# A change to a kernel

A Trainium2 kernel in raw Bass. Each change is traced through the code before it is run; then its result is given, and at the end why.

## The inputs

From the reference program:

~~~python
D_MODEL = 1024
BATCH = 1
SEQ = 512
DEPTH = 2
DEC_BATCH = 8
DEC_SEQ = 8
PAST_LEN = 4096
PAGE_SIZE = 128
N_AB = (DEPTH + 1) // 2
N_C = DEPTH // 2
D_A = D_MODEL // 2
POOL_WINDOWS = (2, 4, 8, 16)
N_POOL_GROUPS = len(POOL_WINDOWS)
POOL_GROUP = D_A // N_POOL_GROUPS
POOL_BUF = max(POOL_WINDOWS) - 1
D_B = D_MODEL // 2
CONV_K = 31
CONV_BUF = CONV_K - 1
D_C = D_MODEL
H_C = 8
CHUNK = 128
D_FF = 2816
FFN_K = 3
FFN_BUF = FFN_K - 1
EPS = 1e-6
kernel_name = "pool_conv_sgu_hybrid_step"
_drawn_inputs = setup_inputs
def setup_inputs(seed: int = 0) -> dict:
    key = jax.random.key(seed)
    ks = jax.random.split(key, 32)
    f32 = jnp.float32
    def nrm(k, shape, scale):
        return jax.random.normal(k, shape, f32) * scale
    return {
        "x_prompt": nrm(ks[0], (BATCH, SEQ, D_MODEL), 1.0),
        "x_sample": nrm(ks[1], (DEC_BATCH, DEC_SEQ, D_MODEL), 1.0),
        "state_pool": nrm(ks[2], (N_AB, DEC_BATCH, POOL_BUF, D_A), 1.0),
        "state_conv": nrm(ks[3], (N_AB, DEC_BATCH, CONV_BUF, D_B), 0.5),
        "state_ffn": nrm(ks[4], (DEPTH, DEC_BATCH, FFN_BUF, 2 * D_FF), 1.0),
        "mix_norm": 1.0 + nrm(ks[5], (DEPTH, D_MODEL), 0.02),
        "w_in_ab": nrm(ks[6], (N_AB, D_MODEL, D_A + 2 * D_B), D_MODEL ** -0.5),
        "pool_w": nrm(ks[7], (N_AB, N_POOL_GROUPS, POOL_GROUP, POOL_GROUP), POOL_GROUP ** -0.5),
        "pool_scale": 0.5 + nrm(ks[8], (N_AB, D_A), 0.05),
        "conv_w": nrm(ks[9], (N_AB, CONV_K, D_B), CONV_K ** -0.5),
        "conv_b": nrm(ks[10], (N_AB, D_B), 0.02),
        "conv_norm_g": 1.0 + nrm(ks[11], (N_AB, D_B), 0.02),
        "conv_norm_b": nrm(ks[12], (N_AB, D_B), 0.02),
        "w_out_ab": nrm(ks[13], (N_AB, D_A + D_B, D_MODEL), (D_A + D_B) ** -0.5),
        "w_in_c": nrm(ks[14], (N_C, D_MODEL, 2 * D_C), D_MODEL ** -0.5),
        "sgu_norm_g": 1.0 + nrm(ks[15], (N_C, D_C), 0.02),
        "sgu_norm_b": nrm(ks[16], (N_C, D_C), 0.02),
        "sgu_w": nrm(ks[17], (N_C, H_C, CHUNK, CHUNK), 0.5 * CHUNK ** -0.5),
        "sgu_bias": 1.0 + nrm(ks[18], (N_C, H_C, CHUNK), 0.1),
        "w_out_c": nrm(ks[19], (N_C, D_C, D_MODEL), D_C ** -0.5),
        "ffn_norm": 1.0 + nrm(ks[20], (DEPTH, D_MODEL), 0.02),
        "w_up": nrm(ks[21], (DEPTH, D_MODEL, 2 * D_FF), D_MODEL ** -0.5),
        "ffn_conv_w": nrm(ks[22], (DEPTH, FFN_K, 2 * D_FF), FFN_K ** -0.5),
        "ffn_conv_b": nrm(ks[23], (DEPTH, 2 * D_FF), 0.02),
        "w_down": nrm(ks[24], (DEPTH, D_FF, D_MODEL), D_FF ** -0.5),
        "final_norm": 1.0 + nrm(ks[25], (D_MODEL,), 0.02),
    }
def setup_inputs(seed=0):
    import zlib
    import numpy as np
    out = dict(_drawn_inputs(seed))
    spreads = {}
    factors = {'conv_b': 3.019,
     'conv_norm_g': 5.11,
     'conv_norm_b': 6.106,
     'sgu_norm_g': 23.207,
     'sgu_norm_b': 23.243,
     'ffn_conv_b': 3.2,
     'final_norm': 22.058,
     'pool_scale': 4.872,
     'ffn_norm': 2.768,
     'sgu_bias': 3.212}
    for name, (base, spread) in spreads.items():
        noise = np.random.default_rng([zlib.crc32(name.encode()), seed]).standard_normal(out[name].shape)
        drawn = base * np.exp(spread * noise) if base else spread * noise
        out[name] = __import__('jax').numpy.asarray(drawn.astype(out[name].dtype))
    for name, factor in factors.items():
        out[name] = (out[name] * factor).astype(out[name].dtype)
    return out
~~~

## The kernel

This version passes the check below. Parts that the changes do not touch are left out, as marked.

~~~python
from contextlib import ExitStack
import concourse.bass as bass
from concourse import mybir
F32 = mybir.dt.float32
F32R = mybir.dt.float32r
ALU = mybir.AluOpType
ACT = mybir.ActivationFunctionType
P = 128
PSUM_BANK = 512
WINDOWS = (2, 4, 8, 16)
def hybrid_trunk(nc, x_prompt, x_sample, state_pool, state_conv, state_ffn, mix_norm, w_in_ab, pool_w,
                 pool_scale, conv_w, conv_b, conv_norm_g, conv_norm_b, w_out_ab, w_in_c, sgu_norm_g,
# ... lines 13 to 15 left out
    _, PR, D = x_prompt.shape
    NS, DS, _ = x_sample.shape
    SM = NS * DS
    T = PR + SM
    HALF = T // 2
    KD = D // P
    DH = D // 2
    KH = DH // P
    DF = w_down.shape[1]
    KF = DF // P
    GROUPS = ((0, 8), (8, 8), (16, KF - 16))
    PB = state_pool.shape[2]
    CB = state_conv.shape[2]
    TAPS = CB + 1
# ... lines 30 to 33 left out
    CH = PR // P
    EPS = 1e-6
    RT = CH + 1
    U_IN0 = 0
    N_IN0 = 3 * KH
# ... lines 39 to 47 left out
    POOL_ORDER = tuple(reversed(range(KH)))
    PAIR_UNIT = (0, 2, 4, 8)
    POOL_UNIT = (6, 7, 10, 11)
    IN0 = [None] * N_IN0
# ... lines 52 to 54 left out
        IN0[u] = g
# ... lines 56 to 67 left out
    rows0 = [("mix_norm", mix_norm, 2 * KD), ("ffn_norm", ffn_norm, 2 * KD), ("final_norm", final_norm, KD),
# ... lines 69 to 71 left out
    at = 0
    for name, _, n in rows0:
        PC[name] = at
        at += n
    NP0 = at
# ... lines 77 to 79 left out
    NPAR = PC["ffn_conv_b"] + 2 * 2 * KF
    FBLK = 2 * 2 * KF
    GL = CB + PR + NS * (CB + DS)
# ... lines 83 to 85 left out
    flat = lambda ap: ap.rearrange("l (t p) -> (l t) p", p=P) if len(ap.shape) == 2 else ap.rearrange("(t p) -> t p", p=P)
    wblocks = lambda w: w.rearrange("(k p) n -> p k n", p=P)
    xp_rows = x_prompt.rearrange("b (r p) d -> p (b r) d", p=P)
    xs_rows = x_sample.rearrange("s t d -> (s t) d")
    yp_rows = y_prompt.rearrange("b (r p) d -> p (b r) d", p=P)
    ys_rows = y_sample.rearrange("s t d -> (s t) d")
    with ExitStack() as ctx:
        def sb(name, shape, dt=F32):
            return ctx.enter_context(nc.sbuf_tensor(name, shape, dt))
        def sem(name):
            return ctx.enter_context(nc.semaphore(name))
        ctx.enter_context(nc.allow_non_contiguous_dma(reason="small state rows"))
        X = sb("residual", [P, KD, T])
        xh = sb("x_hi", [P, KD, T], F32R)
        xl = sb("x_lo", [P, KD, T], F32R)
# ... lines 101 to 105 left out
        par = sb("params", [P, NPAR])
        state_T = sb("ffn_state_T", [P, 2, NS * FB, 2 * KF])
        ident = sb("ident", [P, P])
        ones = sb("ones", [P, P])
        rstd = sb("rstd", [P, T])
        sq = sb("squares", [P, 2, T])
        sqacc = sb("squares_sum", [P, T])
        poolw = sb("pool_w_sb", [P, KH, P])
# ... lines 114 to 118 left out
        arena = sb("arena", [P, ARENA])
# ... lines 120 to 129 left out
        x_rows = cut(0, RT, D)
        conv_o = cut(0, KH, T)
        ag = cut(KH * T, 4, T)
        X1 = RT * D
        par_rows = cut(X1, 6, P)
        pool_rows = cut(X1 + 6 * P, DH)
        conv_rows = cut(X1 + 6 * P + DH, 2, DH)
        pool_tmp = [cut(2 * KH * T, XL), cut(2 * KH * T + XL, XL)]
        D0 = 2 * KH * T + 2 * XL + 2
        d_t = [cut(D0, T), cut(D0 + T, T), sq[:, 0, :], sq[:, 1, :]]
# ... lines 140 to 143 left out
        new_x = sqacc[:, 0:KH * SM].rearrange("p (a b) -> p a b", a=KH)
        new_glu = sqacc[:, KH * SM:2 * KH * SM].rearrange("p (a b) -> p a b", a=KH)
        out_rows0 = [ag[:, 0, 0:DH], ag[:, 1, 0:DH], pool_tmp[0][:, 0:DH], pool_tmp[1][:, 0:DH]]
        state_rows = cut(XA0 + KH * XL, 2 * NS * FB * 2 * KF // P, P)
# ... lines 148 to 150 left out
        stash = cut(F0, (FB + NS * FB), 2 * KF)
        stash_rows = cut(F0 + (FB + NS * FB) * 2 * KF, 7, P)
        F1 = F0 + (FB + NS * FB) * 2 * KF + 7 * P
        xg = cut(F1, 2, T)
        y_rows = cut(F1 + 2 * T, RT, D)
        V = cut(0, KD, T)
        U = cut(KD * T, KD, T)
        gate_w_rows = cut(KD * T, KD, P)
        v_rows = [cut(2 * KD * T + i * RT * P, RT, P) for i in range(2)]
        G0 = 2 * KD * T + 2 * RT * P
        gate_w_T = cut(G0, KD, P)
        gate_b = cut(G0 + KD * P, KD, P)
        rstd_v = cut(G0 + 2 * KD * P, T)
        block_w = state_T[0:SM, 0, :, :].rearrange("p a b -> p (a b)")[:, 0:KD * SM].rearrange("p (h i) -> p h i", h=KD)
        PS = ctx.enter_context(nc.psum_tensor("psum", [P, 8, PSUM_BANK], F32))
        acc = lambda slot: PS[:, 2 * slot:2 * slot + 2, 0:HALF]
        S0, S1, M0, M1 = 4, 5, 6, 7
# ... lines 168 to 173 stand in the diff
        hi_ready, lo_ready, unit_done, acc_free = sem("w_hi_ready"), sem("w_lo_ready"), sem("unit_done"), sem("acc_free")
        const_ready, ident_ready, corr_ready = sem("const_ready"), sem("ident_ready"), sem("corr_ready")
        p0_T, p0_ready, xs_ready, xT = sem("p0_T"), sem("p0_ready"), sem("xs_ready"), sem("x_T")
        setup_T, setup_ready = sem("setup_T"), sem("setup_ready")
        x_ready, xh_ready, xl_ready = sem("x_ready"), sem("xh_ready"), sem("xl_ready")
        sq_ready, sq_added = sem("sq_ready"), sem("sq_added")
        var_mm, std_ready, rinv_ready, diag_ready = sem("var_mm"), sem("std_ready"), sem("rinv_ready"), sem("diag_ready")
        bc_mm, rstd_ready = sem("bc_mm"), sem("rstd_ready")
        sig_ready, glu_ready = sem("sig_ready"), sem("glu_ready")
        conv_step, pads_zero = sem("conv_step"), sem("pads_zero")
        tap_w_ready, conv_mm, conv_whole = sem("tap_w_ready"), sem("conv_mm"), sem("conv_whole")
        new_packed = sem("new_packed")
        win_step, d_ready = sem("win_step"), sem("d_ready")
        pool_mm, hh_ready, h_lo_ready = sem("pool_mm"), sem("hh_ready"), sem("h_lo_ready")
        ya_read, ya_hi, ya_ready = sem("ya_read"), sem("ya_hi"), sem("ya_ready")
        mean_mm, cent_ready = sem("mean_mm"), sem("cent_ready")
        csq_ready, csq_used = sem("csq_ready"), sem("csq_used")
        cn_ready, cs_ready = sem("cn_ready"), sem("cs_ready")
        so_T, so_rows, st_out = sem("state_out_T"), sem("state_out_rows"), sem("st_out")
        fs_T, fs_ready = sem("ffn_state_T_mm"), sem("ffn_state_ready")
        tap0_ready, tap1_ready, tap_ready = sem("tap0_ready"), sem("tap1_ready"), sem("tap_ready")
        silu_ready, h_ready, pad_ready, stash_ready = sem("silu_ready"), sem("h_ready"), sem("pad_ready"), sem("stash_ready")
        stash_T, stash_rows_ready, st_ffn = sem("stash_T"), sem("stash_rows_ready"), sem("st_ffn")
        gw_T, gw_copied, gw_ready = sem("gate_w_T_mm"), sem("gate_w_copied"), sem("gate_w_ready")
        bw_zero, bw_ready = sem("block_w_zero"), sem("block_w_ready")
        vsum = sem("vsum")
        vsq_ready, vsq_added = sem("vsq_ready"), sem("vsq_added")
        vn_ready, va_ready, v_T = sem("vn_ready"), sem("va_ready"), sem("v_T")
        vrow_ready, st_v, z_mm, zb_ready = sem("vrow_ready"), [sem("st_v0"), sem("st_v1")], sem("z_mm"), sem("zb_ready")
        uz_ready = sem("uz_ready")
        y_row_done = sem("y_row_done")
        xg_ready, y_T, yrow_ready, y_scaled, st_y = sem("xg_ready"), sem("y_T"), sem("yrow_ready"), sem("y_scaled"), sem("st_y")
        st_state = sem("st_state")
        block = ctx.enter_context(nc.Block())
        def sums(r):
            return r if r < 2 else r - 1
        def pcol(name, i):
            if isinstance(i, int):
                return par[:, PC[name] + i:PC[name] + i + 1]
# ... lines 213 to 222 stand in the diff
                sp.dma_start(w_raw[slot][:, 0:nk * P].rearrange("p (k n) -> p k n", k=nk), src)\
                    .then_inc(raw_ready[slot], 16)
            def col(w, t):
                v = wblocks(w)
                return v[:, :, t * P:(t + 1) * P] if isinstance(t, int) else v[:, :, bass.ds(t * P, P)]
            def load_rows(u0, n, w, t0=0):
# ... lines 229 to 240 stand in the diff
            sp.wait_ge(so_T, 2)
            sp.dma_start(state_rows, state_ffn.rearrange("l s r (t p) -> (l s r t) p", p=P)
                         .rearrange("(b q) p -> q b p", q=P)).then_inc(ld_fs, 16)
            load_rows(U_OUT0 + KD + 4, 4, w_out_ab[0, DH:D], 4)
            for layer in range(2):
                if layer == 1:
                    load_rows(U_IN1, KD, w_in_c[0], KD)
                    load_rows(U_IN1 + KD, KD, w_in_c[0])
                    load_rows(U_OUT1, KD, w_out_c[0])
                for (t0, n), ub in zip(GROUPS, U_GROUP):
                    u0 = U_FFN[layer] + ub
                    with sp.Fori(0, n) as i:
                        for j in range(2):
                            load(j, i * 2 + (u0 + j), col(w_up[layer], i + (t0 + j * KF)), KD)
                    load_rows(u0 + 2 * n, KD, w_down[layer, t0 * P:(t0 + n) * P])
            for n, r in enumerate((0, 2, CH)):
                sp.wait_ge(y_row_done, n + 1)
                if r < CH:
                    sp.dma_start(yp_rows[:, r, :], y_rows[:, r, :]).then_inc(st_y, 16)
                else:
                    sp.dma_start(ys_rows, y_rows[P - SM:P, CH, :]).then_inc(st_y, 16)
            sp.wait_ge(st_state, 16 * 2)
            sp.wait_ge(st_out, 16 * 4)
            sp.wait_ge(st_ffn, 16 * 6)
            sp.wait_ge(st_v[0], 16 * KD)
            sp.wait_ge(st_v[1], 16 * KD)
            sp.wait_ge(st_y, 16 * RT)
        @block.tensor
        def _(pe):
            def products(q, k, r_at, nk, rh, rl, first, final):
                for n, (w, r) in enumerate(((w_hi, rh), (w_hi, rl), (w_lo, rh))):
                    for half in range(2):
                        last = nc.tensor.matmul(PS[:, 2 * (q % 2) + half, 0:HALF], w[q][:, k * P:(k + 1) * P],
                                                r[:, r_at, half * HALF:(half + 1) * HALF],
                                                start=(first and n == 0), stop=(final and n == 2))
                return last
            def weights(u):
                pe.wait_ge(lo_ready, u + 1)
                if not isinstance(u, int) or u >= 2:
                    pe.wait_ge(acc_free, u - 1)
            def unit(q, u, nk, rh, rl, ready=None, base=0, middle=None, r0=0, order=None):
                weights(u)
                order = order or range(nk)
                for at, k in enumerate(order):
                    if ready is not None:
                        pe.wait_ge(ready, base + at + 1)
                    last = products(q, k, r0 + k, nk, rh, rl, at == 0, at == nk - 1)
                    if middle is not None and at == nk // 2:
                        middle()
                last.then_inc(unit_done, 1)
            def two_units(u, nk, rh, rl, ready, base):
                for q in range(2):
                    weights(u + q)
                    for k in range(nk - 1):
                        if q == 0:
                            pe.wait_ge(ready, base + k + 1)
                        products((u + q) % 4, k, k, nk, rh, rl, k == 0, False)
                pe.wait_ge(ready, base + nk)
                for q in range(2):
                    products((u + q) % 4, nk - 1, nk - 1, nk, rh, rl, False, True).then_inc(unit_done, 1)
            def row_sums(src, first=True, final=True):
                for r in range(RT):
                    lo = r * P if r < CH else T - P
                    last = nc.tensor.matmul(PS[:, S0, r:r + 1], src[:, lo:lo + P], ones[:, 0:1],
                                            start=(first and r == 0), stop=(final and r == RT - 1),
                                            skip_group_check=True)
                return last
            def spread(r):
                pe.wait_ge(diag_ready, r + 1)
                nc.tensor.matmul(PS[:, M0, 0:PR], ones[:, :], diag[:, 0:CH, :], start=True, stop=True)
                nc.tensor.matmul(PS[:, M1, 0:SM], ones[:, :], diag[:, CH, P - SM:P], start=True, stop=True)\
                    .then_inc(bc_mm, 1)
# ... lines 313 to 359 stand in the diff
                    pe.wait_ge(conv_whole, c)
                for n in range(PE_TAPS):
                    k = V_TAPS + n
                    pe.wait_ge(tap_w_ready, PE_TAPS * c + n + 1)
                    nc.tensor.matmul(PS[:, S0, 0:PR], tap_w[:, n, :], glu[:, c, k:k + PR],
                                     start=(n == 0), stop=(n == PE_TAPS - 1))
                    last = nc.tensor.matmul(PS[:, S1, 0:SM], tap_w[:, n, :],
                                            smp(glu[:, c, CB + PR:GL], CB + DS)[:, :, k:k + DS],
                                            start=(n == 0), stop=(n == PE_TAPS - 1))
                last.then_inc(conv_mm, 1)
            def pool_map(n):
# ... lines 371 to 377 stand in the diff
                    last = nc.tensor.matmul(PS[:, M0 + half, 0:HALF], poolw[:, POOL_ORDER[n], :],
                                            d_t[n][:, half * HALF:(half + 1) * HALF], start=True, stop=True)
                last.then_inc(pool_mm, 1)
            def conv_mean(c):
                for half in range(2):
                    last = nc.tensor.matmul(PS[:, M0 + half, 0:HALF], ones[:, :],
                                            conv_o[:, c, half * HALF:(half + 1) * HALF],
                                            start=(c == 0), stop=(c == KH - 1))
                return last
            def in_units(*us):
                for u in us:
                    unit(u % 4, U_IN0 + u, KD, xh, xl)
# ... lines 390 to 406 left out
            def ya_unit(m):
                unit(m % 4, U_OUT0 + m, KH, hh, hl, ya_ready if m == 0 else None, 0, order=POOL_ORDER)
# ... lines 409 to 421 left out
            for g in range(KH):
                last = nc.tensor.transpose(PS[0:SM, M1, g * P:(g + 1) * P], new_x[:, g, :], ident[:, :])
            last.then_inc(so_T, 1)
# ... lines 425 to 433 left out
            pe.wait_ge(rstd_ready, 2)
# ... lines 435 to 437 left out
            for c in range(KH):
                last = nc.tensor.transpose(PS[0:SM, M1, c * P:(c + 1) * P], new_glu[:, c, :], ident[:, :])
            last.then_inc(so_T, 1)
# ... lines 441 to 445 left out
            for b in range(nb):
                bank, c = (M0, M1, S1)[b // 4], b % 4
                last = nc.tensor.transpose(PS[:, bank, c * P:(c + 1) * P], state_rows[:, b, :], ident[:, :])
            last.then_inc(fs_T, 1)
# ... lines 450 to 455 left out
            def ffn(layer):
                n = 2 * layer + 1
                r = (2, 5)[layer]
                for g, ((t0, nt), ub) in enumerate(zip(GROUPS, U_GROUP)):
                    u0 = U_FFN[layer] + ub
                    last_group = g == len(GROUPS) - 1
                    if g == 0:
                        unit(0, u0, KD, xh, xl, xl_ready, KD * n)
                        norm_sums(n, r)
                        def middle():
# ... lines 466 to 478 left out
                    if last_group:
                        pe.wait_ge(stash_ready, 2 * 2 * KF * (layer + 1))
                        flat_stash = stash.rearrange("p a b -> p (a b)")
                        at = 0
                        for b in range(7):
                            n_ = FB * 2 * KF if b == 0 else min(P, (FB + NS * FB) * 2 * KF - at)
                            last = nc.tensor.transpose(PS[0:n_, (M0, M1)[b // 4], (b % 4) * P:(b % 4 + 1) * P],
                                                       flat_stash[:, at:at + n_], ident[:, :])
                            at += n_
                        last.then_inc(stash_T, 1)
# ... lines 489 to 493 left out
            def out_rows(j, m):
# ... lines 495 to 501 left out
                nc.tensor.transpose(PS[:, M1, 0:P], xg[:, j, T - P:T], ident[:, :]).then_inc(y_T, 1)
# ... lines 503 to 510 left out
            pe.wait_ge(rstd_ready, 4)
            for h in range(KD):
                last = nc.tensor.transpose(PS[:, M0 + h // 4, (h % 4) * P:(h % 4 + 1) * P], gate_w_rows[:, h, :],
                                           ident[:, :])
            last.then_inc(gw_T, 1)
# ... lines 516 to 518 left out
            def v_turn(m):
                pe.wait_ge(va_ready, m + 1)
                if m == 0:
                    pe.wait_ge(rstd_ready, 5)
# ... lines 523 to 526 left out
                nc.tensor.transpose(PS[0:SM, M1, 0:P], V[:, m, PR:T], ident[:, :]).then_inc(v_T, 1)
            def gate(m):
                pe.wait_ge(vrow_ready, 2 * m + 2)
                if m == 0:
                    pe.wait_ge(gw_ready, 1)
                    pe.wait_ge(bw_ready, 16 * NS)
# ... lines 533 to 541 left out
            unit(0, u0, KD, xh, xl)
            pe.wait_ge(vsum, KD - 1)
            for half in range(2):
                last = nc.tensor.matmul(PS[:, S0 + half, 0:HALF], ones[:, :], sq[:, 0, half * HALF:(half + 1) * HALF],
                                        start=True, stop=True)
            last.then_inc(mean_mm, 1)
            unit(1, u0 + 1, KD, xh, xl)
            unit(2, u0 + 2, KD, xh, xl)
# ... lines 550 to 552 left out
            unit(3, u0 + 3, KD, xh, xl, middle=lambda: spread(4))
            unit(0, u0 + 4, KD, xh, xl)
            v_turn(0)
            unit(1, u0 + 5, KD, xh, xl)
            v_turn(1)
            gate(0)
            unit(2, u0 + 6, KD, xh, xl)
            v_turn(2)
            gate(1)
            unit(3, u0 + 7, KD, xh, xl)
# ... lines 563 to 567 left out
            unit(2, U_OUT1 + 2, KD, hh, hl)
            unit(3, U_OUT1 + 3, KD, hh, hl)
            plain_units(U_OUT1 + 4, KD, hh, hl, KD - 4)
            ffn(1)
            ud = N_UNITS - KD
            nt = GROUPS[-1][1]
            for m in range(2, KD):
                out_rows(m % 2, m - 2)
                unit(m % 4, ud + m, nt, hh, hl)
            out_rows(0, KD - 2)
            out_rows(1, KD - 1)
# ... lines 579 to 598 stand in the diff
                    act.wait_ge(unit_done, u - 3)
                nc.scalar.activation(w_hi[slot][:, 0:nk * P], w_raw[slot % 2][:, 0:nk * P], ACT.Copy).then_inc(hi_ready, 1)
            def split_n(u):
                if u < N_UNITS:
                    split(u % 4, u, u // 2, tiles_of(u))
            def norm_in(n, m, r, gname, gi):
                gain_hi(n, m, gname, gi)
                square(n, m, r)
            def gain_hi(n, m, gname, gi):
                act.wait_ge(*((x_ready, m + 1) if n == 0 else (acc_free, X_FINAL[n] + m + 1)))
                nc.scalar.activation(xh[:, m, :], X[:, m, :], ACT.Identity, bias=0.0,
                                     scale=pcol(gname, gi)).then_inc(xh_ready, 1)
            def square(n, m, r):
# ... lines 612 to 617 left out
                dst = sqacc[:, :] if m == 0 else sq[:, m % 2, :]
                nc.scalar.activation(dst, X[:, m, :], ACT.Square).then_inc(sq_ready, 1)
            def root(r, width):
                act.wait_ge(var_mm, sums(r + 1))
                nc.scalar.activation(std[:, :], PS[:, S0, 0:RT], ACT.Sqrt, bias=eps[:, 0:1],
                                     scale=1.0 / width).then_inc(std_ready, 1)
            def take_rstd(r, dst):
                act.wait_ge(bc_mm, r + 1)
# ... lines 626 to 647 stand in the diff
                    smp(PS[:, S1, c * NS * PB:(c + 1) * NS * PB], PB), ACT.Copy)
            last.then_inc(setup_ready, 1)
            for b in range(2):
                act.wait_ge(setup_T, 3 + b)
                for c in range(KH):
                    last = nc.scalar.activation(
# ... lines 654 to 662 stand in the diff
                else:
                    act.wait_ge(setup_ready, 1)
                for n in range(PE_TAPS):
                    nc.scalar.activation(tap_w[:, n, :], ident[:, :], ACT.Copy,
                                         scale=pcol("conv_w", (V_TAPS + n) * KH + c)).then_inc(tap_w_ready, 1)
            def sigmoid(p):
                act.wait_ge(acc_free, PAIR_UNIT[p] + 2)
                gate_t = ag[:, 2 * (p % 2) + 1, :]
                nc.scalar.activation(gate_t, gate_t, ACT.Sigmoid).then_inc(sig_ready, 1)
            def pool_hi(n):
                g = POOL_ORDER[n]
                act.wait_ge(pool_mm, n + 1)
                nc.scalar.activation(halves(d_t[n]), PS[:, M0:M1 + 1, 0:HALF], ACT.Identity, bias=0.0,
                                     scale=pcol("pool_scale", g)).then_inc(ya_read, 1)
                act.wait_ge(ya_read, n + 1)
                nc.scalar.activation(hh[:, g, :], d_t[n], ACT.Copy).then_inc(ya_hi, 1)
            diagonals(0)
            for u in range(1, N_IN0):
                split_n(u + 3)
# ... lines 682 to 701 left out
            def state_rows_out(first, bank, n, dst_rows, dst):
                nc.scalar.activation(dst_rows[0:n, :], PS[0:n, bank, :], ACT.Copy).then_inc(so_rows, 1)
# ... lines 704 to 712 left out
            for m in range(1, KD):
# ... lines 714 to 727 left out
                if m == 6:
                    take_rstd(1, rstd)
                    for c in range(KH):
# ... lines 731 to 734 left out
                        nc.scalar.activation(hh[:, KH + c, :], conv_o[:, c, :], ACT.Copy).then_inc(hh_ready, 1)
# ... lines 736 to 748 left out
            def ffn(layer):
                n = 2 * layer + 1
                r = (2, 5)[layer]
                for g, ((t0, nt), ub) in enumerate(zip(GROUPS, U_GROUP)):
                    u0 = U_FFN[layer] + ub
                    c0 = layer * KF + t0
                    def product_hi(i):
# ... lines 756 to 759 left out
                        nc.scalar.activation(smp(dst[:, PR:T]), smp(cv[:, 2, PR:PR + NS * (FB + DS)], FB + DS)[:, :, FB:],
                                             ACT.Copy).then_inc(hh_ready, 1)
                    def step(i, ahead, before=None, start=False):
                        for j in range(2):
# ... lines 764 to 772 left out
                            nc.scalar.activation(cv[:, j, :], up[:, j, 0:CL], ACT.Identity,
                                                 bias=pcol("ffn_conv_b", ti + layer * 2 * KF),
                                                 scale=pcol("ffn_conv_w", ti + layer * FK * 2 * KF)).then_inc(tap0_ready, 1)
# ... lines 776 to 814 left out
            def stash_rows_out(layer):
# ... lines 816 to 820 left out
                nc.scalar.activation(sr[:, P:4 * P], PS[:, M0, P:4 * P], ACT.Copy).then_inc(stash_rows_ready, 1)
# ... lines 822 to 832 left out
            def take_y(m):
                act.wait_ge(y_T, m + 1)
                nc.scalar.activation(y_rows[:, 0:CH, m * P:(m + 1) * P],
                                     PS[:, M0, :].rearrange("p (r c) -> p r c", r=CH), ACT.Copy).then_inc(yrow_ready, 1)
# ... lines 837 to 857 left out
            for m in range(2, KD):
                split_n(U_IN1 + m + 3)
                if m == 5:
                    act.wait_ge(gw_ready, 1)
                    act.wait_ge(bw_zero, 1)
                    for s in range(NS):
                        act.dma_start(block_w[s * DS:(s + 1) * DS, :, s * DS:(s + 1) * DS],
                                      gate_w_T[0:DS, :, 0:DS]).then_inc(bw_ready, 16)
# ... lines 866 to 869 left out
            def v_take(m):
# ... lines 871 to 876 left out
                nc.scalar.activation(v_rows[m % 2][0:SM, CH, :], PS[0:SM, M1, 0:P], ACT.Copy).then_inc(vrow_ready, 1)
                act.wait_ge(vrow_ready, 2 * m + 2)
                act.dma_start(sgu_v_prompt[0, 0, :, m * P:(m + 1) * P], v_rows[m % 2][:, CH - 1, :]).then_inc(st_v[m % 2], 16)
                act.dma_start(sgu_v_sample[0, :, :, m * P:(m + 1) * P].rearrange("s t p -> (s t) p"),
                              v_rows[m % 2][0:SM, CH, :]).then_inc(st_v[m % 2], 16)
            def uz_hi(m):
                act.wait_ge(uz_ready, m + 1)
                nc.scalar.activation(hh[:, m, :], U[:, m, :], ACT.Copy).then_inc(hh_ready, 1)
# ... lines 885 to 912 left out
            for m in range(KD):
                split_n(U_OUT1 + m + 3)
                norm_in(3, m, 5, "ffn_norm", KD + m)
            ffn(1)
            root(6, D)
            act.wait_ge(rinv_ready, 7)
            for r in (1, 3):
                nc.scalar.activation(y_rows[:, r, :], y_rows[:, r, :], ACT.Copy, scale=rinv[:, r:r + 1])\
# ... lines 921 to 924 left out
        def _(pool):
            nc.gpsimd.memset(ones[:, :], 1.0).then_inc(const_ready, 1)
            pool.wait_ge(const_ready, 1)
            nc.gpsimd.affine_select(out=ident[:, :], in_=ones[:, :], compare_op=ALU.is_equal, fill=0.0, base=0,
                                    pattern=[[-1, P]], channel_multiplier=1).then_inc(ident_ready, 1)
            nc.gpsimd.memset(eps[:, :], EPS).then_inc(const_ready, 1)
            at = 0
            for w in WINDOWS:
                for j in range(w - 1):
                    nc.gpsimd.memset(corr[:, at:at + 1], w / (j + 1)).then_inc(corr_ready, 1)
                    at += 1
# ... lines 936 to 939 left out
            def split_n(u):
                if u < N_UNITS:
                    split(u % 4, u, tiles_of(u))
            def add_square(n, m):
                pool.wait_ge(sq_ready, KD * n + m + 1)
                if m > 1:
                    pool.wait_ge(sq_added, (KD - 1) * n + m - 1)
                nc.gpsimd.tensor_tensor(sqacc[:, :], sqacc[:, :], sq[:, m % 2, :], ALU.add).then_inc(sq_added, 1)
            split_n(0)
# ... lines 949 to 956 stand in the diff
            def windows(n):
                g = POOL_ORDER[n]
                pool.wait_ge(acc_free, U_IN0 + POOL_UNIT[n] + 1)
                if n == 0:
                    pool.wait_ge(corr_ready, sum(WINDOWS) - len(WINDOWS))
                    pool.wait_ge(setup_ready, 4)
                    pool.wait_ge(bc_mm, 1)
                else:
                    pool.wait_ge(d_ready, n)
                nc.gpsimd.tensor_copy(smp(new_x[:, g, :]), smp(xa[:, g, PB + PR:XL], PB + DS)[:, :, PB:])\
# ... lines 967 to 978 left out
                nc.gpsimd.tensor_tensor(src[:, PB:PB + w - 1], src[:, PB:PB + w - 1], corr[:, c0:c0 + w - 1], ALU.mult)\
                    .then_inc(win_step, 1)
                pool.wait_ge(win_step, steps[0] + 1)
                nc.gpsimd.tensor_scalar(src[:, PB:XL], src[:, PB:XL], 1.0 / w, 1.0, ALU.mult, ALU.mult)\
# ... lines 983 to 985 left out
                nc.gpsimd.tensor_tensor(d_t[n][:, 0:PR], src[:, PB:PB + PR], xa[:, g, PB:PB + PR], ALU.subtract)
                new = lambda v: smp(v[:, PB + PR:XL], PB + DS)[:, :, PB:]
                nc.gpsimd.tensor_tensor(smp(d_t[n][:, PR:T]), new(src), new(xa[:, g, :]), ALU.subtract)\
# ... lines 989 to 1007 left out
            for c in range(KH):
                last = nc.gpsimd.tensor_copy(smp(new_glu[:, c, :]), smp(glu[:, c, CB + PR:GL], CB + DS)[:, :, CB:])
            last.then_inc(new_packed, 1)
# ... lines 1011 to 1015 left out
            pool.wait_ge(xl_ready, 2 * KD)
            nc.gpsimd.memset(up[:, :, 0:FB], 0.0).then_inc(pads_zero, 1)
            def ffn(layer):
                for g, ((t0, nt), ub) in enumerate(zip(GROUPS, U_GROUP)):
# ... lines 1020 to 1027 left out
                    def step(i, ahead, start=False):
                        for j in range(2):
# ... lines 1030 to 1040 left out
                            nc.gpsimd.tensor_copy(
                                dst[:, FB:, :].rearrange("p (s r) o -> p s (r o)", r=FB),
                                smp(up[:, j, FB + PR:UL], FB + DS)[:, :, DS:DS + FB]).then_inc(stash_ready, 1)
# ... lines 1044 to 1093 left out
            pool.wait_ge(xl_ready, 4 * KD)
# ... lines 1095 to 1099 left out
        def _(dve):
            def x_lo(n, m, gname, gi):
                dve.wait_ge(xh_ready, KD * n + m + 1)
                nc.vector.scalar_tensor_tensor(out=xl[:, m, :], in0=X[:, m, :], scalar=pcol(gname, gi),
                                               in1=xh[:, m, :].bitcast(F32), op0=ALU.mult, op1=ALU.subtract)\
                    .then_inc(xl_ready, 1)
            def residual(u, m):
                dve.wait_ge(unit_done, u + 1)
                nc.vector.tensor_tensor(halves(X[:, m, :]), acc(u % 2), halves(X[:, m, :]), ALU.add)\
                    .then_inc(acc_free, 1)
            def factors(r):
# ... lines 1111 to 1113 left out
                if r < 6:
                    for t in range(RT):
                        last = nc.vector.tensor_scalar(diag[:, t, :], ident[:, :], rinv[:, t:t + 1], None, ALU.mult)
                    last.then_inc(diag_ready, 1)
            def scaled(u, dst):
                dve.wait_ge(unit_done, u + 1)
                nc.vector.tensor_tensor(halves(dst), acc(u % 2), halves(rstd[:, :]), ALU.mult).then_inc(acc_free, 1)
            def scaled_padded(slot, u, dst, pad):
                dve.wait_ge(unit_done, u + 1)
                nc.vector.tensor_tensor(dst[:, pad:pad + HALF], PS[:, 2 * slot, 0:HALF], rstd[:, 0:HALF], ALU.mult)
                nc.vector.tensor_tensor(dst[:, pad + HALF:pad + PR], PS[:, 2 * slot + 1, 0:PR - HALF],
                                        rstd[:, HALF:PR], ALU.mult)
                n = NS * (pad + DS)
                nc.vector.tensor_tensor(smp(dst[:, pad + PR:pad + PR + n], pad + DS)[:, :, pad:],
                                        smp(PS[:, 2 * slot + 1, PR - HALF:HALF]), smp(rstd[:, PR:T]), ALU.mult)\
# ... lines 1129 to 1139 stand in the diff
                if u in POOL_UNIT:
                    scaled_padded(u % 2, U_IN0 + u, xa[:, IN0[u], :], PB)
                    return
                p = PAIR_UNIT.index(u - u % 2)
                if p >= 2:
                    dve.wait_ge(glu_ready, 2 * p - 2)
                scaled(U_IN0 + u, ag[:, 2 * (p % 2) + u % 2, :])
            def make_glu(c):
                if c == 0:
                    dve.wait_ge(pads_zero, 2)
                    dve.wait_ge(setup_ready, 4)
                a_t, g_t = ag[:, 2 * (c % 2), :], ag[:, 2 * (c % 2) + 1, :]
                dve.wait_ge(sig_ready, c + 1)
                nc.vector.tensor_tensor(glu[:, c, CB:CB + PR], a_t[:, 0:PR], g_t[:, 0:PR], ALU.mult)\
                    .then_inc(glu_ready, 1)
                nc.vector.tensor_tensor(smp(glu[:, c, CB + PR:GL], CB + DS)[:, :, CB:], smp(a_t[:, PR:T]),
                                        smp(g_t[:, PR:T]), ALU.mult).then_inc(glu_ready, 1)
            steps_made = [0]
            def conv(c, third):
                dve.wait_ge(glu_ready, 2 * c + 2)
                for k in range(third * V_TAPS // 3, (third + 1) * V_TAPS // 3):
                    w = pcol("conv_w", k * KH + c)
                    sides = ((conv_o[:, c, 0:PR], glu[:, c, k:k + PR]),
                             (smp(conv_o[:, c, PR:T]), smp(glu[:, c, CB + PR:GL], CB + DS)[:, :, k:k + DS]))
# ... lines 1164 to 1172 left out
            def combine(c):
                dve.wait_ge(conv_mm, c + 1)
                dve.wait_ge(conv_step, 2 * V_TAPS * (c + 1))
                nc.vector.tensor_tensor(conv_o[:, c, 0:PR], PS[:, S0, 0:PR], conv_o[:, c, 0:PR], ALU.add)
# ... lines 1177 to 1222 left out
            dve.wait_ge(rstd_ready, 2)
            for c in range(KH):
                nc.vector.tensor_tensor(conv_o[:, c, :], conv_o[:, c, :], rstd[:, :], ALU.mult).then_inc(cn_ready, 1)
# ... lines 1226 to 1235 left out
            def ffn(layer):
                n = 2 * layer + 1
                r = (2, 5)[layer]
                for g, ((t0, nt), ub) in enumerate(zip(GROUPS, U_GROUP)):
                    u0 = U_FFN[layer] + ub
                    c0 = layer * KF + t0
                    def product_lo(i):
# ... lines 1243 to 1249 left out
                        nc.vector.tensor_tensor(smp(lo_[:, PR:T]), smp(cv[:, 2, PR:PR + NS * (FB + DS)], FB + DS)[:, :, FB:],
                                                smp(hi_[:, PR:T].bitcast(F32)), ALU.subtract).then_inc(h_lo_ready, 1)
# ... lines 1252 to 1271 left out
                    if g == 0:
                        factors(r)
                        dve.wait_ge(rstd_ready, r + 1)
# ... lines 1275 to 1286 left out
            dve.wait_ge(rstd_ready, 4)
# ... lines 1288 to 1296 left out
            def z_bias(m):
                dve.wait_ge(z_mm, m + 1)
                nc.vector.tensor_tensor(V[:, m, 0:PR].rearrange("p (c i) -> p c i", c=CH),
                                        PS[:, S0, :].rearrange("p (c i) -> p c i", c=CH),
                                        gate_b[:, m:m + 1, :].to_broadcast([P, CH, P]), ALU.add).then_inc(zb_ready, 1)
                nc.vector.tensor_tensor(smp(V[:, m, PR:T]), smp(PS[:, S1, 0:SM]),
                                        gate_b[:, m:m + 1, 0:DS].to_broadcast([P, NS, DS]), ALU.add).then_inc(zb_ready, 1)
# ... lines 1304 to 1321 left out
            dve.wait_ge(rstd_ready, 5)
# ... lines 1323 to 1348 left out
            for n, r in enumerate((0, 2, CH)):
# ... lines 1350 to 1352 left out
                else:
                    rows = y_rows[P - SM:P, CH, :]
                    nc.vector.tensor_scalar(rows, rows, rinv[P - SM:P, CH:CH + 1], None, ALU.mult).then_inc(y_row_done, 1)
# ... lines 1356 to 1359 left out
def kernel(**inputs):
# ... lines 1361 to 1370 left out
    sp, sc, sf = (arrays[f"in_state_{n}"].shape for n in ("pool", "conv", "ffn"))
# ... lines 1372 to 1383 left out
~~~

## The check

Each version is built for the chip and then run in the instruction-level simulator with its race detector on. The run must end, and the outputs must be finite and agree with the reference within bounds. A version can fail by a data race, a semaphore race, a deadlock, NaN or inf, wrong values, a read of memory that it has not written, or a refusal by the build. The simulator fills memory that was never written with NaN and refuses most reads of bytes that still belong to an earlier tile.

## Change 1, to the kernel above

~~~diff
--- before.py
+++ after.py
@@ -168,6 +168,7 @@
         halves = lambda v: v.rearrange("p (a t) -> p a t", a=2)
         smp = lambda v, n=DS: v.rearrange("p (s t) -> p s t", t=n)
         ld_x = [sem(f"ld_x{q}") for q in range(KD // 2)]
+        ld_xs, ld_mix = sem("ld_x_samples"), sem("ld_mix_norm")
         ld_p0, ld_par, ld_pw = sem("ld_p0"), sem("ld_par"), sem("ld_pool_w")
         ld_cs, ld_fs, ld_gw, ld_gb = sem("ld_conv_state"), sem("ld_ffn_state"), sem("ld_gate_w"), sem("ld_gate_b")
         raw_ready = [sem("raw_ready0"), sem("raw_ready1")]
@@ -213,10 +214,6 @@
             return par[:, bass.ds(i + PC[name], 1)]
         @block.sync
         def _(sp):
-            for q in range(KD // 2):
-                cols = slice(2 * q * P, 2 * (q + 1) * P)
-                sp.dma_start(x_rows[0:SM, CH, cols], xs_rows[:, cols]).then_inc(ld_x[q], 16)
-                sp.dma_start(x_rows[:, 0:CH, cols], xp_rows[:, :, cols]).then_inc(ld_x[q], 16)
             def load(slot, u, src, nk):
                 if not isinstance(u, int) or u >= 2:
                     sp.wait_ge(lo_ready, u - 1)
@@ -229,12 +226,30 @@
                 with sp.Fori(0, n // 2) as i:
                     for j in range(2):
                         load(j, i * 2 + (u0 + j), col(w, i * 2 + (t0 + j)), w.shape[0] // P)
-            for u in range(N_IN0):
+            for q in range(KD // 2):
+                cols = slice(2 * q * P, 2 * (q + 1) * P)
+                sp.dma_start(x_rows[:, 0:CH, cols], xp_rows[:, :, cols]).then_inc(ld_x[q], 16)
+                if q < 2:
+                    load(q, U_IN0 + q, col(w_in_ab[0], IN0[q]), KD)
+            at = 2 * KD
+            for _, ap, n in rows0[1:]:
+                sp.dma_start(par_rows[at:at + n, 0, :], flat(ap)).then_inc(ld_p0, 16)
+                at += n
+            sp.dma_start(pool_rows[0:NS * PB, :], state_pool.rearrange("l s r d -> (l s r) d")).then_inc(ld_par, 16)
+            sp.dma_start(par_rows[0:TAPS * KH, 1, :], conv_w.rearrange("l k (t p) -> (l k t) p", p=P)).then_inc(ld_par, 16)
+            cw = ffn_conv_w.rearrange("l k (t p) -> (l k t) p", p=P)
+            for b in range(3):
+                sp.dma_start(par_rows[0:FBLK, 2 + b, :], cw[b * FBLK:(b + 1) * FBLK, :]).then_inc(ld_par, 16)
+            sp.dma_start(par_rows[0:FBLK, 5, :], flat(ffn_conv_b)).then_inc(ld_par, 16)
+            for b in range(2):
+                sp.dma_start(conv_rows[0:4 * CB, b, :],
+                             state_conv[0, 4 * b:4 * b + 4].rearrange("s r d -> (s r) d")).then_inc(ld_cs, 16)
+            for u in range(2, N_IN0):
                 load(u % 2, U_IN0 + u, col(w_in_ab[0], IN0[u]), KD)
-                if u == 1:
-                    for b in range(2):
-                        sp.dma_start(conv_rows[0:4 * CB, b, :],
-                                     state_conv[0, 4 * b:4 * b + 4].rearrange("s r d -> (s r) d")).then_inc(ld_cs, 16)
+                if u == 3:
+                    sp.dma_start(poolw[:, :, :], pool_w[0].rearrange("g i o -> i g o")).then_inc(ld_pw, 16)
+                    sp.dma_start(pool_sample[0, :, 0:PB - DS, :], state_pool[0, :, DS:PB, :]).then_inc(st_state, 16)
+                    sp.dma_start(conv_sample[0, :, 0:CB - DS, :], state_conv[0, :, DS:CB, :]).then_inc(st_state, 16)
             load_rows(U_OUT0, KD, w_out_ab[0, 0:DH])
             load_rows(U_OUT0 + KD, 4, w_out_ab[0, DH:D])
             sp.wait_ge(conv_whole, KH)
@@ -313,47 +328,61 @@
             def norm_sums(n, r):
                 pe.wait_ge(sq_added, (KD - 1) * (n + 1))
                 row_sums(sqacc).then_inc(var_mm, 1)
-            pe.wait_ge(ident_ready, 1)
-            pe.wait_ge(ld_p0, 16 * len(rows0))
-            nc.tensor.transpose(PS[:, M1, 0:NP0], par_rows[0:NP0, 0, :], ident[0:NP0, 0:NP0]).then_inc(p0_T, 1)
-            for k in range(KD):
-                b = 2 * (k % 4)
-                pe.wait_ge(ld_x[k // 2], 32)
-                if b + 1 == M1:
-                    pe.wait_ge(p0_ready, 1)
-                if k >= 4:
-                    pe.wait_ge(x_ready, k - 3)
-                    pe.wait_ge(xs_ready, k - 3)
+            def turn_x(k):
+                b = S0 + 2 * (k % 2)
+                pe.wait_ge(ld_x[k // 2], 16)
+                if k >= 2:
+                    pe.wait_ge(x_ready, k - 1)
+                    pe.wait_ge(xs_ready, k - 1)
                 for r in range(CH):
                     nc.tensor.transpose(PS[:, b, r * P:(r + 1) * P], x_rows[:, r, k * P:(k + 1) * P], ident[:, :])
                 nc.tensor.transpose(PS[:, b + 1, 0:SM], x_rows[0:SM, CH, k * P:(k + 1) * P], ident[0:SM, 0:SM])\
                     .then_inc(xT, 1)
+            def first_products(k):
+                for q in range(2):
+                    if k == 0:
+                        weights(q)
+                    pe.wait_ge(xl_ready, k + 1)
+                    last = products(q, k, k, KD, xh, xl, k == 0, k == KD - 1)
+                    if k == KD - 1:
+                        last.then_inc(unit_done, 1)
+            pe.wait_ge(ident_ready, 1)
+            pe.wait_ge(ld_mix, 16)
+            nc.tensor.transpose(PS[:, 0, 0:2 * KD], par_rows[0:2 * KD, 0, :], ident[0:2 * KD, 0:2 * KD]).then_inc(p0_T, 1)
+            pe.wait_ge(ld_xs, 16)
+            for k in range(KD):
+                turn_x(k)
+                if k == 1:
+                    pe.wait_ge(p0_ready, 1)
+                if k >= 2:
+                    first_products(k - 2)
+            first_products(KD - 2)
+            first_products(KD - 1)
             pe.wait_ge(x_ready, KD)
             pe.wait_ge(xs_ready, KD)
-            unit(0, U_IN0, KD, xh, xl, xl_ready, 0)
+            norm_sums(0, 0)
+            pe.wait_ge(ld_p0, 16 * (len(rows0) - 1))
+            nc.tensor.transpose(PS[:, M1, P:P + NP0], par_rows[0:NP0, 0, :], ident[0:NP0, 0:NP0])
             pe.wait_ge(ld_par, 16 * 6)
+            for c in range(KH):
+                last = nc.tensor.transpose(PS[:, S1, c * NS * PB:(c + 1) * NS * PB],
+                                           pool_rows[0:NS * PB, c * P:(c + 1) * P], ident[0:NS * PB, 0:NS * PB])
+            last.then_inc(setup_T, 1)
+            spread(0)
             at = 0
             for b, n in ((1, TAPS * KH), (2, FBLK), (3, FBLK), (4, FBLK), (5, FBLK)):
                 last = nc.tensor.transpose(PS[:, S0, at:at + n], par_rows[0:n, b, :], ident[0:n, 0:n])
                 at += n
             last.then_inc(setup_T, 1)
-            for c in range(KH):
-                last = nc.tensor.transpose(PS[:, S1, c * NS * PB:(c + 1) * NS * PB],
-                                           pool_rows[0:NS * PB, c * P:(c + 1) * P], ident[0:NS * PB, 0:NS * PB])
-            last.then_inc(setup_T, 1)
             pe.wait_ge(ld_cs, 32)
+            pe.wait_ge(rstd_ready, 1)
+            pe.wait_ge(p0_ready, 2)
             for b in range(2):
                 for c in range(KH):
                     last = nc.tensor.transpose(PS[:, M0 + b, c * 4 * CB:(c + 1) * 4 * CB],
                                                conv_rows[0:4 * CB, b, c * P:(c + 1) * P],
                                                ident[0:4 * CB, 0:4 * CB])
                 last.then_inc(setup_T, 1)
-            pe.wait_ge(setup_ready, 1)
-            norm_sums(0, 0)
-            def middle0():
-                pe.wait_ge(setup_ready, 4)
-                spread(0)
-            unit(1, U_IN0 + 1, KD, xh, xl, middle=middle0)
             def conv_taps(c):
                 pe.wait_ge(glu_ready, 2 * c + 2)
                 if c:
@@ -371,7 +400,7 @@
                 pe.wait_ge(d_ready, n + 1)
                 if n == 0:
                     pe.wait_ge(ld_pw, 16)
-                    pe.wait_ge(rstd_ready, 1)
+                    pe.wait_ge(setup_ready, 4)
                 else:
                     pe.wait_ge(ya_read, n)
                 for half in range(2):
@@ -579,20 +608,8 @@
             norm_sums(4, 6)
         @block.scalar
         def _(act):
-            at = 0
-            for name, ap, n in rows0:
-                act.dma_start(par_rows[at:at + n, 0, :], flat(ap)).then_inc(ld_p0, 16)
-                at += n
-            act.dma_start(par_rows[0:TAPS * KH, 1, :], conv_w.rearrange("l k (t p) -> (l k t) p", p=P)).then_inc(ld_par, 16)
-            cw = ffn_conv_w.rearrange("l k (t p) -> (l k t) p", p=P)
-            for b in range(3):
-                n = FBLK
-                act.dma_start(par_rows[0:n, 2 + b, :], cw[b * n:(b + 1) * n, :]).then_inc(ld_par, 16)
-            act.dma_start(par_rows[0:FBLK, 5, :], flat(ffn_conv_b)).then_inc(ld_par, 16)
-            act.dma_start(pool_rows[0:NS * PB, :], state_pool.rearrange("l s r d -> (l s r) d")).then_inc(ld_par, 16)
-            act.dma_start(poolw[:, :, :], pool_w[0].rearrange("g i o -> i g o")).then_inc(ld_pw, 16)
-            act.dma_start(pool_sample[0, :, 0:PB - DS, :], state_pool[0, :, DS:PB, :]).then_inc(st_state, 16)
-            act.dma_start(conv_sample[0, :, 0:CB - DS, :], state_conv[0, :, DS:CB, :]).then_inc(st_state, 16)
+            act.dma_start(par_rows[0:2 * KD, 0, :], flat(mix_norm)).then_inc(ld_mix, 16)
+            act.dma_start(x_rows[0:SM, CH, :], xs_rows).then_inc(ld_xs, 16)
             def split(slot, u, pair, nk):
                 act.wait_ge(raw_ready[slot % 2], (pair + 1) * 16)
                 if not isinstance(u, int) or u >= 4:
@@ -626,22 +643,23 @@
                 nc.scalar.activation(dst[:, 0:PR], PS[:, M0, 0:PR], ACT.Copy)
                 nc.scalar.activation(dst[:, PR:T], PS[:, M1, 0:SM], ACT.Copy).then_inc(rstd_ready, 1)
             act.wait_ge(p0_T, 1)
-            nc.scalar.activation(par[:, 0:NP0], PS[:, M1, 0:NP0], ACT.Copy).then_inc(p0_ready, 1)
+            nc.scalar.activation(par[:, 0:2 * KD], PS[:, 0, 0:2 * KD], ACT.Copy).then_inc(p0_ready, 1)
             act.wait_ge(p0_ready, 1)
             for m in range(KD):
                 act.wait_ge(xT, m + 1)
-                nc.scalar.activation(X[:, m, PR:T], PS[:, 2 * (m % 4) + 1, 0:SM], ACT.Copy).then_inc(xs_ready, 1)
+                nc.scalar.activation(X[:, m, PR:T], PS[:, S0 + 2 * (m % 2) + 1, 0:SM], ACT.Copy).then_inc(xs_ready, 1)
                 act.wait_ge(xs_ready, m + 1)
                 gain_hi(0, m, "mix_norm", m)
-                if m in (0, 4):
-                    split_n(m // 4)
-            for m in range(KD):
+                if m < 2:
+                    split_n(m)
                 square(0, m, 0)
-                if m == 4:
-                    split_n(2)
-            act.wait_ge(setup_T, 1)
+            split_n(2)
+            root(0, D)
+            take_rstd(0, rstd)
+            nc.scalar.activation(par[:, 2 * KD:NP0], PS[:, M1, P + 2 * KD:P + NP0], ACT.Copy).then_inc(p0_ready, 1)
+            split_n(3)
+            act.wait_ge(setup_T, 2)
             nc.scalar.activation(par[:, NP0:NPAR], PS[:, S0, 0:NPAR - NP0], ACT.Copy).then_inc(setup_ready, 1)
-            act.wait_ge(setup_T, 2)
             for c in range(KH):
                 last = nc.scalar.activation(
                     smp(xa[:, c, PB + PR:XL], PB + DS)[:, :, 0:PB],
@@ -654,9 +672,6 @@
                         smp(glu[:, c, CB + PR:GL], CB + DS)[:, 4 * b:4 * b + 4, 0:CB],
                         smp(PS[:, M0 + b, c * 4 * CB:(c + 1) * 4 * CB], CB), ACT.Copy)
                 last.then_inc(setup_ready, 1)
-            root(0, D)
-            split_n(3)
-            take_rstd(0, rstd)
             def diagonals(c):
                 if c:
                     act.wait_ge(conv_mm, c)
@@ -949,8 +964,7 @@
             split_n(1)
             for m in range(1, KD):
                 add_square(0, m)
-                if m == 4:
-                    split_n(2)
+            split_n(2)
             nc.gpsimd.memset(xa[:, :, 0:PB], 0.0).then_inc(pads_zero, 1)
             nc.gpsimd.memset(glu[:, :, 0:CB], 0.0).then_inc(pads_zero, 1)
             steps = [0]
@@ -1129,11 +1143,10 @@
                     .then_inc(acc_free, 1)
             for k in range(KD):
                 dve.wait_ge(xT, k + 1)
-                nc.vector.tensor_copy(X[:, k, 0:PR], PS[:, 2 * (k % 4), :]).then_inc(x_ready, 1)
-                if k >= 2:
-                    x_lo(0, k - 2, "mix_norm", k - 2)
-            for m in range(KD - 2, KD):
-                x_lo(0, m, "mix_norm", m)
+                nc.vector.tensor_copy(X[:, k, 0:PR], PS[:, S0 + 2 * (k % 2), :]).then_inc(x_ready, 1)
+                if k >= 1:
+                    x_lo(0, k - 1, "mix_norm", k - 1)
+            x_lo(0, KD - 1, "mix_norm", KD - 1)
             factors(0)
             dve.wait_ge(rstd_ready, 1)
             def evacuate(u):
~~~

### Trace

1. Hunks in order.
- New semaphores `ld_xs`, `ld_mix`.
- SP queue: `x_rows[:, 0:CH, cols]` loads with weight loads 0 and 1 between them; parameter and pool state rows move to SP; `poolw` and two state copies are issued after load 3.
- PE: `turn_x` uses banks 4/5 and 6/7, `first_products` uses banks 0 to 3, mix_norm transposes to bank 0, the p0 rows to M1 columns 128 up, and the setup transposes are reordered.
- `pool_map(0)` waits on `setup_ready` 4.
- ACT: two DMAs remain, squares are interleaved with `gain_hi`, root and rstd come before setup.
- Pool: `split_n(2)` after the adds.
- DVE: banks S0/M0, with `x_lo` lagging by one.

2. DMA counts. `ld_x[q]` gets one DMA, and PE waits 16. The sample rows use `ld_xs`, waited at 16 before any `turn_x`. `ld_mix` covers `par_rows[0:16,0,:]`. SP starts at `at = 2 * KD` with `rows0[1:]`, and PE waits `16 * (len(rows0) - 1)`. `rows0[0]` is mix_norm with 16 rows, so the rows tile exactly. `ld_par`: pool_rows 1, conv_w 1, ffn_conv_w 3, ffn_conv_b 1 gives 6, waited as 96. `ld_cs`: 2, waited as 32. Every wait is for a full total, so no partial count of two DMAs in flight is trusted.

3. SP progress. Loads 0 and 1 have u below 2 and no wait. Load 2 waits `lo_ready` 1, load 3 waits 2, load 4 waits 3. All setup loads come before load 2, so no setup row depends on a split. `poolw` waits only behind load 3 and is first used in `pool_map(0)`.

4. Bank reuse in `turn_x`. k=0: transposes to 4 and 5. k=1: 6 and 7. k=2: back to 4/5 after `x_ready` 1 and `xs_ready` 1. k=3: after 2 and 2. k=7: after 6 and 6, that is, turn 5 drained. DVE reads `S0 + 2 * (k % 2)`, ACT reads one bank higher; both match. The Trainium skill makes same-bank, same-quadrant access by two engines a collision, even at other columns; here the reader's bank is never the one PE is writing.

5. Is bank 0 free for the first product? ACT reads `PS[:, 0, 0:2 * KD]` and increments `p0_ready`; PE waits for 1 at k=1, and `first_products(0)` runs at k=2. At k=0 n=0 each of banks 0 to 3 gets `start=True`; the transposes between go to banks 4 to 7, so no clear of has_written bits reaches an open group. `final` is true only at k=7, and each q increments `unit_done` once: total 2, as before.

6. Is there a cycle at the start? PE at k=2 needs `lo_ready` 1 and 2 and `xl_ready` 1. ACT m=0 needs xT 1 and x_ready 1, does split 0, then a square. ACT m=1 needs xT 2 and x_ready 2, then split 1. Both turns were issued without drain waits. Pool does splits 0 and 1 before adding. DVE emits x_lo 0 at k=1 after xT 2, and x_lo 1 at k=2 after xT 3; xT 3 comes from `turn_x(2)`, ahead of `first_products(0)`. Middle trip: `first_products(3)` at k=5 needs xl_ready 4, made by DVE at k=4. Last: xl_ready 8 is made after the loop. Square's inner waits (lines 612 to 617) are left out; buffer reuse at m=3 would need the add of m=1, and Pool reaches it after split 1. No cycle is visible.

7. Norm chain. `norm_sums(0,0)` waits sq_added 7, made before Pool's split 2. It writes S0 after x_ready 8 and xs_ready 8. ACT reaches root after split 2, whose raw data needs only lo_ready 1. While root reads S0, PE writes M1 and S1. `spread(0)` waits diag_ready 1, which follows std_ready, so root's read is finished before PE writes the parameters to S0.

8. Could the p0 columns be lost in M1? They lie at 128 to 128+NP0; spread writes columns 0:64 of M1 with start. The PSUM page says start clears bits, not data, and no later accumulation reads them. ACT reads them after bc_mm 1, and PE touches only S0 until `p0_ready` 2. ACT maps `P + 2 * KD` to par column 16; the offsets agree.

9. Setup order. setup_T 1 is now the pool rows, 2 the parameters; ACT waits for 2 before reading both. Conv transposes to M0 and M1 wait on rstd_ready 1 and p0_ready 2, so both banks are drained. Increments 3 and 4 match `3 + b`.

10. Late parameters: who can read par columns 16 up too early? ACT's own use lies after setup_T 3, which PE issues only after p0_ready 2. DVE's conv and Pool's windows lie behind setup_ready 4. The conv taps weights on ACT wait setup_ready 1. The x_lo calls at the start use only mix_norm, behind xh_ready.

11. rstd_ready 1 used to imply setup finished; does DVE now overwrite live rows? Evacuations 0 and 1 write `ag`, elements 2304 to 3456, over `x_rows`, whose last transpose precedes unit_done on PE. The parameter rows start at 5120. Any evacuation of unit 2 or later needs a PE unit issued after all setup transposes. `pool_tmp` spans 4608 to 6030 and `d_t[0]` starts at 6032, over par, pool and conv rows, but Pool waits setup_ready 4. XA0 is on a left-out line; the xa memset stays behind all squares, hence after all x transposes.

12. pool_map(0) drops its rstd wait, but PE already waited rstd_ready 1, and setup_ready 4 proves ACT has drained M0/M1. The S0/S1 taps follow glu_ready, behind the same count.

13. Weighing: no fault was found. The riskiest new access is the p0 block sharing M1 with spread and then with the conv transposes; `pe.wait_ge(p0_ready, 2)` closes it. The other is early evacuation into `ag`, closed by PE order before unit_done. The forecast is a pass, with doubt left for the omitted square and split lines.

Verdict before the run: it passes the check (chance of passing: 87 in 100).

### Result

The version passed the check.

## Why change 1 passed

A near version failed with a data race:

~~~text
RaceCondition: Single-core race (core 0)
WRITE(arena) without proper synchronization with prior op WRITE(arena) that updates ld_mix_norm to 16, but this WRITE only waited on ld_mix_norm >= 0. Both are SDMA packets (numbered per (queue, engine) ring, over the whole run, in the order their producers registered them): prior is packets on HWDGE queue of Activation (qActDynamicHW) engines 0,1,2,3,4,5,6,7,8,9,10,11,12,13,14,15 (#0 on engine 0); current is packets on HWDGE queue of SP (qSPDynamicHW) engines 0,1,2,3,4,5,6,7,8,9,10,11,12,13,14,15 (#6 on engine 0): different DMA queues, and nothing but a waited semaphore orders packets across  [cut]
[cut]
~~~

From that version to this one:

~~~diff
--- before.py
+++ after.py
@@ -232,6 +232,6 @@
                 if q < 2:
                     load(q, U_IN0 + q, col(w_in_ab[0], IN0[q]), KD)
-            at = 0
-            for _, ap, n in rows0:
+            at = 2 * KD
+            for _, ap, n in rows0[1:]:
                 sp.dma_start(par_rows[at:at + n, 0, :], flat(ap)).then_inc(ld_p0, 16)
                 at += n
@@ -362,5 +362,5 @@
             pe.wait_ge(xs_ready, KD)
             norm_sums(0, 0)
-            pe.wait_ge(ld_p0, 16 * (len(rows0)))
+            pe.wait_ge(ld_p0, 16 * (len(rows0) - 1))
             nc.tensor.transpose(PS[:, M1, P:P + NP0], par_rows[0:NP0, 0, :], ident[0:NP0, 0:NP0])
             pe.wait_ge(ld_par, 16 * 6)
~~~

The easiest break is `par_rows`, now filled from two queues. ACT issues `act.dma_start(par_rows[0:2 * KD, 0, :], flat(mix_norm))` on `ld_mix`. SP fills the rest, starting at `at = 2 * KD` and looping over `rows0[1:]`. `rows0[0]` is `mix_norm` with 2 * 8 = 16 rows, so SP starts at row 16 and no row has two writers. PE waits `ld_mix` for 16 and `ld_p0` for `16 * (len(rows0) - 1)` before it transposes the whole block.

The near version started at `at = 0` over all of `rows0`, so SP wrote rows 0 to 15 again. Its wait of `16 * (len(rows0))` matched its own increments and was not the fault. The message reports two unordered writes to the arena, the prior one raising `ld_mix_norm` to 16, the current one from SP's queue. The part shown does not print the rows. SP packet #6 is likely the first parameter load, since four x loads and two weight loads precede it. SP never waits on `ld_mix`. The message states the deciding rule: on different DMA queues only a waited semaphore orders packets. The DMA skill page agrees that nothing orders DMAs across engines without a completion semaphore.

The new PSUM sharing is also closed: `pe.wait_ge(p0_ready, 2)` stands before the conv state transposes into M0 and M1.

On a chip. No chip run of this version is shown, and a pass in the simulator leaves that open.

The trace in hindsight. The forecast was right. Step 2 decided the place the near version broke: it found that `rows0[1:]` from `2 * KD` and the 16 `mix_norm` rows "tile exactly", and that the wait counts one load fewer. Steps 8 and 9 close the M1 sharing. Step 6 rested on the left-out waits of `square`, step 7 on the left-out start of `factors`, and step 11 on the unseen `XA0`. The pass settles these doubts for the simulator only.

To carry over. When one load of a block moves to another DMA queue under its own semaphore, check that the loop left behind drops that entry, starts at the next row and is awaited for one load fewer. Two queues writing the same rows race unless a semaphore wait orders them.
